# A change to a kernel

A Trainium2 kernel in raw Bass. Each change is traced through the code before it is run; then its result is given, and at the end why.

## The inputs

From the reference program:

~~~python
D_MODEL = 1024
BATCH = 1
SEQ = 1024
DEPTH = 1
MIX_WIDTH = D_MODEL
GLA_WIDTH = MIX_WIDTH // 2
POOL_WIDTH = MIX_WIDTH - GLA_WIDTH
GLA_HEADS = 4
GLA_DV = GLA_WIDTH // GLA_HEADS
GLA_DK = GLA_DV // 2
GLA_KEY_WIDTH = GLA_HEADS * GLA_DK
GLA_GATE_RANK = 16
GLA_TAU = 16.0
GLA_CHUNK = 64
POOL_WINDOWS = (2, 4, 8, 16)
POOL_GROUPS = len(POOL_WINDOWS)
POOL_GROUP_WIDTH = POOL_WIDTH // POOL_GROUPS
PEER_HEADS = 8
PEER_NKEYS = 128
PEER_EXPERTS = PEER_NKEYS * PEER_NKEYS
PEER_QDIM = 256
PEER_HALF = PEER_QDIM // 2
PEER_TOPK = 16
PEER_TOKEN_BLOCK = 128
N_MOD = 6
EPS = 1e-6
IN_SIZES = (GLA_KEY_WIDTH, GLA_KEY_WIDTH, GLA_WIDTH, GLA_WIDTH, GLA_GATE_RANK, GLA_GATE_RANK, POOL_WIDTH)
IN_COLS = sum(IN_SIZES)
IN_SPLITS = tuple(int(s) for s in np.cumsum(IN_SIZES)[:-1])
kernel_name = "hybrid_gla_pool_peer_encoder_layer"
_drawn_inputs = setup_inputs
def setup_inputs(seed: int = 0) -> dict:
    key = jax.random.key(seed)
    ks = jax.random.split(key, 24)
    L, D = DEPTH, D_MODEL
    f32 = jnp.float32
    def nrm(k, shape, scale):
        return jax.random.normal(k, shape, f32) * scale
    def gain(k, shape):
        return 1.0 + 0.01 * jax.random.normal(k, shape, f32)
    return {
        "x": jax.random.normal(ks[0], (BATCH, SEQ, D), f32),
        "c": jax.random.normal(ks[1], (BATCH, D), f32),
        "w_mod": nrm(ks[2], (L, D, N_MOD * D), 0.5 * D ** -0.5),
        "b_mod": nrm(ks[3], (L, N_MOD * D), 0.01),
        "g_pre_mix": gain(ks[4], (L, D)),
        "g_post_mix": gain(ks[5], (L, D)),
        "w_in": nrm(ks[6], (L, D, IN_COLS), D ** -0.5),
        "w_alpha_f": nrm(ks[7], (L, GLA_GATE_RANK, GLA_KEY_WIDTH), GLA_GATE_RANK ** -0.5),
        "b_alpha_f": nrm(ks[8], (L, GLA_KEY_WIDTH), 0.01),
        "w_alpha_b": nrm(ks[9], (L, GLA_GATE_RANK, GLA_KEY_WIDTH), GLA_GATE_RANK ** -0.5),
        "b_alpha_b": nrm(ks[10], (L, GLA_KEY_WIDTH), 0.01),
        "g_gla_head": gain(ks[11], (L, GLA_WIDTH)),
        "w_pool": nrm(ks[12], (L, POOL_GROUPS, POOL_GROUP_WIDTH, POOL_GROUP_WIDTH), POOL_GROUP_WIDTH ** -0.5),
        "pool_scale": gain(ks[13], (L, POOL_WIDTH)),
        "w_out": nrm(ks[14], (L, MIX_WIDTH, D), MIX_WIDTH ** -0.5),
        "g_pre_ffn": gain(ks[15], (L, D)),
        "g_post_ffn": gain(ks[16], (L, D)),
        "w_peer_q": nrm(ks[17], (L, D, PEER_HEADS * PEER_QDIM), D ** -0.5),
        "peer_sub_keys": nrm(ks[18], (L, PEER_HEADS, 2, PEER_NKEYS, PEER_HALF), PEER_HALF ** -0.5),
        "peer_u": nrm(ks[19], (L, PEER_EXPERTS, D), D ** -0.5),
        "peer_v": nrm(ks[20], (L, PEER_EXPERTS, D), PEER_HEADS ** -0.5),
    }
def setup_inputs(seed=0):
    import zlib
    import numpy as np
    out = dict(_drawn_inputs(seed))
    spreads = {}
    factors = {'g_pre_mix': 2.835,
     'g_post_mix': 3.119,
     'b_alpha_f': 7.443,
     'b_alpha_b': 6.528,
     'g_gla_head': 4.303,
     'pool_scale': 3.539,
     'g_post_ffn': 8.0}
    for name, (base, spread) in spreads.items():
        noise = np.random.default_rng([zlib.crc32(name.encode()), seed]).standard_normal(out[name].shape)
        drawn = base * np.exp(spread * noise) if base else spread * noise
        out[name] = jnp.asarray(drawn.astype(out[name].dtype))
    for name, factor in factors.items():
        out[name] = (out[name] * factor).astype(out[name].dtype)
    return out
~~~

## The kernel

This version passes the check below. Parts that the changes do not touch are left out, as marked.

~~~python
from contextlib import ExitStack
import numpy as np
import concourse.bass as bass
from concourse import mybir
F32 = mybir.dt.float32
F32R = mybir.dt.float32r
U32 = mybir.dt.uint32
ALU = mybir.AluOpType
ACT = mybir.ActivationFunctionType
AX = mybir.AxisListType.X
P = 128
D = 1024
S = 1024
# ... lines 14 to 18 left out
GLA_HEADS, GLA_DK, GLA_DV = 4, 64, 128
PAIRS = GLA_HEADS // 2
CHUNK = 64
NCHUNK = S // CHUNK
TAU = 16.0
# ... lines 24 to 26 left out
HEADS, NKEYS, TOPK = 8, 128, 16
QTILES = 2 * HEADS
# ... lines 29 to 100 left out
def modulate_transposed(g, tag, xn, hf, tp, scale, shift, sems, act, dve, pe):
# ... lines 102 to 109 left out
    if act is not None:
        for k in range(KC):
# ... lines 112 to 114 left out
            act.activation(hf[k % 2][:], tp[k % 2][:], ACT.Identity, bias=shift[:, k:k + 1],
                           scale=scale[:, k:k + 1]).then_inc(s_hf, 1)
# ... lines 117 to 122 left out
def mod_column(g, dve, col, w):
    return dve.scalar_tensor_tensor(w, w, 1.0, g.silu_row[:], ALU.mult, ALU.mult, accum_out=g.mod[:, bass.ds(col, 1)])
def modulation(g):
# ... lines 126 to 144 left out
    with nc.psum_tensor("tp_a0", [P, S], F32) as tp0, nc.psum_tensor("tp_a1", [P, S], F32) as tp1, nc.Block() as block:
# ... lines 146 to 160 left out
        def _(act):
# ... lines 162 to 170 left out
            act.activation(g.rstd[:, 0:TT], g.ssq[:, 0:TT], ACT.Sqrt, scale=1.0 / D, bias=g.eps[:]).then_inc(root_ready, 1)
# ... lines 172 to 177 left out
        def _(dve):
# ... lines 179 to 182 left out
            for t in range(TT):
                last = dve.tensor_scalar(x[:, t, :], x[:, t, :], g.rstd[:, t:t + 1], None, ALU.mult)
# ... lines 185 to 193 left out
            dve.scalar_tensor_tensor(g.scale1[:], g.mod[:, KC:2 * KC], 1.0, g.vec("g_pre_mix"), ALU.add, ALU.mult)\
# ... lines 195 to 207 left out
def projections(g):
# ... lines 209 to 235 left out
    with nc.psum_tensor("acc_b0", [P, S], F32) as acc0, nc.psum_tensor("acc_b1", [P, S], F32) as acc1, \
# ... lines 237 to 258 left out
        def _(act):
# ... lines 260 to 279 left out
            def pool_group_out(n):
                act.wait_ge(pool_mm, n + 1)
                act.activation(g.z[:, 8 + n, :], acc[0][:], ACT.Copy, scale=g.vec("pool_scale")[:, n:n + 1])\
# ... lines 283 to 290 left out
        def _(dve):
# ... lines 292 to 313 left out
            dve.scalar_tensor_tensor(g.scale2[:], g.mod[:, 4 * KC:5 * KC], 1.0, g.vec("g_pre_ffn"), ALU.add, ALU.mult)
            dve.tensor_tensor(g.gate_cols[:, 0:KC], g.mod[:, 2 * KC:3 * KC], g.vec("g_post_mix"), ALU.mult)
            dve.tensor_tensor(g.gate_cols[:, KC:], g.mod[:, 5 * KC:6 * KC], g.vec("g_post_ffn"), ALU.mult)
# ... lines 317 to 323 left out
            def pool_group(n, w):
# ... lines 325 to 338 left out
                dve.scalar_tensor_tensor(pooled[:], body, 1.0 / w, p, ALU.mult, ALU.subtract)
                for e in range(2):
                    cols = slice(0, PAD) if e == 0 else slice(S - PAD, S)
                    dve.tensor_tensor(edge_tmp[:, e * PAD:(e + 1) * PAD], src[:, PAD + cols.start:PAD + cols.stop],
                                      edges[:, n, e * PAD:(e + 1) * PAD], ALU.mult)
# ... lines 344 to 384 left out
                    tile_product(pe, acc[s], w_hi[s], w_lo[s], g.a_hi, g.a_lo).then_inc(tile_done, 1)
            pe.wait_ge(lo_ready, QKRP + 1)
            tile_product(pe, acc[0], w_hi[0], w_lo[0], g.a_hi, g.a_lo).then_inc(tile_done, 1)
            pe.wait_ge(lo_ready, QKRP + 1 + VP)
            pe.wait_ge(tile_out, QKRP)
            for t in range(TT):
                if t >= 2:
                    pe.wait_ge(v_out, t - 1)
                if t in POOL_AT:
                    pool_product(POOL_AT[t])
                if t in ROWS_AT:
                    make_rows(ROWS_AT[t])
                dst = acc[1][:, (t % 2) * HALF:(t % 2 + 1) * HALF]
                for k in range(KC):
                    ah, al = g.a_hi[:, k, t * P:(t + 1) * P], g.a_lo[:, k, t * P:(t + 1) * P]
                    pe.matmul(dst, ah, wv_hi[:, k, :], start=k == 0, stop=False)
                    pe.matmul(dst, ah, wv_lo[:, k, :], start=False, stop=False)
                    last = pe.matmul(dst, al, wv_hi[:, k, :], start=False, stop=k == KC - 1)
                last.then_inc(v_done, 1)
            pool_product(3)
            make_rows(3)
def decays(g):
    nc, i, sem = g.nc, g.i, g.sem
    reset = g.at("reset", 68, [P, S])
    la = g.at("la", 72, [P, PAIRS, S])
    prefix = g.at("prefix", 80, [P, PAIRS, S])
    tail = g.at("tail", 88, [P, PAIRS, S])
    e_q = g.at("e_q", 96, [P, PAIRS, S])
    e_inv = g.at("e_inv", 104, [P, PAIRS, S])
    e_end = g.at("e_end", 112, [P, PAIRS, S])
    g.q_dec = [g.at(f"q_dec{d}", (187, 144)[d], [P, PAIRS, S]) for d in range(2)]
    g.k_inv = [g.at(f"k_inv{d}", 128 + 24 * d, [P, PAIRS, S]) for d in range(2)]
    g.k_end = [g.at(f"k_end{d}", 136 + 24 * d, [P, PAIRS, S]) for d in range(2)]
    g.gamma = g.at("gamma", 168, [P, 2, PAIRS, NCHUNK])
    soft = [g.at(f"softplus{n}", 169 + 8 * n, [P, PAIRS, S]) for n in range(2)]
    w_alpha = g.at("w_alpha", 185, [P, GLA_HEADS * GLA_DK])
    consts_in, weights_in = sem("reset_in"), sem("small_w_in")
    logits, logit_out, ln_ready, scan_ready, tail_ready, exps_ready, k_end_done = (sem(n) for n in (
        "logits", "logit_out", "ln_ready", "scan_ready", "tail_ready", "exps_ready", "k_end_done"))
    with ExitStack() as banks:
        lps = [banks.enter_context(nc.psum_tensor(f"logit{n}", [P, S], F32)) for n in range(PAIRS)]
        block = banks.enter_context(nc.Block())
        flat = lambda a: a[:].rearrange("p a b -> p (a b)")
        chunks = lambda a, pair: a[:, pair, :].rearrange("p (n c) -> p n c", c=CHUNK)
        last_of = lambda a, pair: chunks(a, pair)[:, :, CHUNK - 1:CHUNK]
        @block.sync
        def _(sp):
            sp.dma_start(w_alpha[:], i["w_alpha"]).then_inc(weights_in, 16)
            sp.dma_start(reset[:], i["reset"]).then_inc(consts_in, 16)
        @block.tensor
        def _(pe):
            pe.wait_ge(weights_in, 16)
            for d in range(2):
                if d:
                    pe.wait_ge(logit_out, 1)
                rows = slice(64 * d, 64 * d + RANK)
                for pair in range(PAIRS):
                    for half in range(2):
                        cols = slice(half * HALF, (half + 1) * HALF)
                        last = pe.matmul(lps[pair][:, cols], w_alpha[rows, pair * P:(pair + 1) * P], g.za[rows, cols],
                                         start=True, stop=True)
                last.then_inc(logits, 1)
        @block.scalar
        def _(act):
            def softplus(d):
                act.wait_ge(logit_out, d + 1)
                if d:
                    act.wait_ge(scan_ready, d)
                act.activation(flat(soft[0]), flat(la), ACT.Abs)
                act.drain()
                act.activation(flat(soft[0]), flat(soft[0]), ACT.Exp, scale=-1.0)
                act.drain()
                act.activation(flat(soft[1]), flat(soft[0]), ACT.Ln, bias=1.0).then_inc(ln_ready, 1)
            softplus(0)
            for d in range(2):
                act.wait_ge(scan_ready, d + 1)
                for pair in range(PAIRS):
                    act.activation(g.gamma[:, d, pair, :], last_of(prefix, pair).squeeze(2), ACT.Exp, scale=1.0 / TAU)
                act.wait_ge(tail_ready, d + 1)
                b = prefix if d == 0 else e_end
# ... lines 465 to 479 stand in the diff
                bias = g.vec("b_alpha_f" if d == 0 else "b_alpha_b")
                dve.wait_ge(logits, d + 1)
                for pair in range(PAIRS):
                    last = dve.tensor_scalar(la[:, pair, :], lps[pair][:], bias[:, pair:pair + 1], None, ALU.add)
                last.then_inc(logit_out, 1)
            logit(0)
            dve.wait_ge(consts_in, 16)
            for d in range(2):
                dve.wait_ge(logit_out, d + 1)
                dve.wait_ge(ln_ready, d + 1)
                dve.scalar_tensor_tensor(flat(la), flat(la), 0.0, flat(soft[1]), ALU.min, ALU.subtract)
                dve.drain()
                for pair in range(PAIRS):
                    last = dve.tensor_tensor_scan(prefix[:, pair, :], reset[:], la[:, pair, :], 0.0, ALU.mult, ALU.add)
                last.then_inc(scan_ready, 1)
                dve.drain()
                for pair in range(PAIRS):
                    total = last_of(prefix, pair).to_broadcast([P, NCHUNK, CHUNK])
# ... lines 498 to 503 stand in the diff
                        last = dve.tensor_tensor(chunks(e_end, pair), total, chunks(tail, pair), ALU.subtract)
                last.then_inc(tail_ready, 1)
                if d == 0:
                    logit(1)
                q, k = g.z[:, 0:2, :].rearrange("p a b -> p (a b)"), g.z[:, 2:4, :].rearrange("p a b -> p (a b)")
                dve.wait_ge(exps_ready, 3 * d + 1)
                dve.scalar_tensor_tensor(flat(g.q_dec[d]), q, GLA_DK ** -0.5, flat(e_q), ALU.mult, ALU.mult)
# ... lines 511 to 516 stand in the diff
    k_tok = [g.at(f"k_tok{d}", 68 + 8 * d, [P, TT, PAIRS * P]) for d in range(2)]
    state = g.at("state", 84, [P, 2, PAIRS, NCHUNK, GLA_DV])
    scores = [g.at(f"scores{n}", 169 + 0.5 * n, [P, P]) for n in range(4)]
    kt_ps, kt_out, upd_ps, upd_done, sc_ps, sc_out, o_ps_done, o_out = (sem(n) for n in (
        "kt_ps", "kt_out", "upd_ps", "upd_done", "sc_ps", "sc_out", "o_done", "o_out"))
    o_ssq, o_root, o_rstd = sem("o_ssq"), sem("o_root"), sem("o_rstd")
    junk = g.at("junk_o", 172, [P, GLA_DV])
    g.wo_raw = [g.at(f"wo_raw{s}", kb, [P, D]) for s, kb in enumerate((48, 116, 120, 124))]
    g.wo_in = [sem(f"wo_in{s}") for s in range(WO_RING)]
    steps = NCHUNK - 1
    with ExitStack() as banks:
        bank = lambda name: banks.enter_context(nc.psum_tensor(name, [P, 4, P], F32))
        tr = [bank(f"tr{n}") for n in range(2)]
        upd = [[bank(f"upd{d}{n}") for n in range(2)] for d in range(2)]
        ops = upd
        sps = [bank(f"sps{n}") for n in range(2)]
        block = banks.enter_context(nc.Block())
        groups = [(d, pair, q) for d in range(2) for pair in range(PAIRS) for q in range(TT // 4)]
        chunk_at = lambda d, n: n if d == 0 else NCHUNK - 1 - n
        @block.sync
        def _(sp):
            for n in range(WO_RING):
                sp.dma_start(g.wo_raw[n][:], i["w_out"][:, MIX_ORDER[n], :]).then_inc(g.wo_in[n], 16)
        @block.tensor
        def _(pe):
            for n, (d, pair, q) in enumerate(groups):
                if n >= 2:
                    pe.wait_ge(kt_out, n - 1)
                for t in range(4):
                    cols = slice((4 * q + t) * P, (4 * q + t + 1) * P)
                    last = pe.transpose(tr[n % 2][:, t, :], g.k_end[d][:, pair, cols], g.ident)
                last.then_inc(kt_ps, 1)
            pe.wait_ge(kt_out, len(groups))
            for n in range(steps):
                if n >= 2:
                    pe.wait_ge(upd_done, n - 1)
                for d in range(2):
                    c = chunk_at(d, n)
                    rows = slice(CHUNK * (c % 2), CHUNK * (c % 2) + CHUNK)
                    for pair in range(PAIRS):
                        for h in range(2):
                            head = 2 * pair + h
                            last = pe.matmul(upd[d][n % 2][h * GLA_DK:(h + 1) * GLA_DK, pair, :],
                                             k_tok[d][rows, c // 2, pair * P + h * GLA_DK:pair * P + (h + 1) * GLA_DK],
                                             g.v[rows, c // 2, head * GLA_DV:(head + 1) * GLA_DV], start=True, stop=True)
                last.then_inc(upd_ps, 1)
            def score(n):
                t, head = n // GLA_HEADS, n % GLA_HEADS
                pair, keys = head // 2, slice(GLA_DK * (head % 2), GLA_DK * (head % 2 + 1))
                cols = slice(t * P, (t + 1) * P)
                if n >= 2:
                    pe.wait_ge(sc_out, n - 1)
                for d in range(2):
                    last = pe.matmul(sps[n % 2][:, d, :], g.k_inv[d][keys, pair, cols], g.q_dec[d][keys, pair, cols],
                                     start=True, stop=True)
                last.then_inc(sc_ps, 1)
            score(0)
            for n in range(TT * GLA_HEADS):
                t, head = n // GLA_HEADS, n % GLA_HEADS
                pair, keys = head // 2, slice(GLA_DK * (head % 2), GLA_DK * (head % 2 + 1))
                if n + 1 < TT * GLA_HEADS:
                    score(n + 1)
                pe.wait_ge(sc_out, n + 1)
                if head == 0 and t >= 2:
                    pe.wait_ge(o_out, t - 1)
                if n == 0:
                    pe.wait_ge(upd_done, steps)
                cols = slice(head * GLA_DV, (head + 1) * GLA_DV)
                dst = ops[t % 2][head % 2][:, pair, :]
                pe.matmul(dst, scores[n % 4][:], g.v[:, t, cols], start=True, stop=False)
                for half in range(2):
                    c = 2 * t + half
                    rows = slice(CHUNK * half, CHUNK * (half + 1))
                    for d in range(2):
                        last = pe.matmul(dst[rows, :], g.q_dec[d][keys, pair, c * CHUNK:(c + 1) * CHUNK],
                                         state[keys, d, pair, c, :], start=False, stop=d == 1)
                if head == GLA_HEADS - 1:
                    last.then_inc(o_ps_done, 1)
        @block.vector
        def _(dve):
# ... lines 597 to 604 left out
            for n in range(steps):
                dve.wait_ge(upd_ps, n + 1)
                for d in range(2):
                    c, nxt = chunk_at(d, n), chunk_at(d, n + 1)
                    for pair in range(PAIRS):
                        last = dve.scalar_tensor_tensor(state[:, d, pair, nxt, :], state[:, d, pair, c, :],
                                                        g.gamma[:, d, pair, c:c + 1], upd[d][n % 2][:, pair, :],
                                                        ALU.mult, ALU.add)
# ... lines 613 to 627 left out
        def _(act):
            for t in range(TT):
# ... lines 630 to 638 left out
                act.activation(g.rstd[:, cols], g.ssq[:, cols], ACT.Sqrt, scale=1.0 / GLA_DV, bias=g.eps[:]).then_inc(o_root, 1)
                act.wait_ge(o_rstd, t + 1)
                for head in range(GLA_HEADS):
                    n = t * GLA_HEADS + head
                    last = act.activation(g.o[:, t, head * GLA_DV:(head + 1) * GLA_DV], ops[t % 2][head % 2][:, head // 2, :],
                                          ACT.Copy, scale=g.rstd[:, n:n + 1])
# ... lines 645 to 647 left out
def mix_out(g):
# ... lines 649 to 667 left out
    with ExitStack() as banks:
# ... lines 669 to 671 left out
        flat = lambda a: a[:].rearrange("p a b -> p (a b)")
# ... lines 673 to 701 left out
        def _(act):
# ... lines 703 to 708 left out
            def modulate(t):
# ... lines 710 to 712 left out
                for k in range(KC):
                    last = act.activation(hf[t % 2][:, k, :], otp[t % 2][:, k, :], ACT.Identity,
                                          bias=g.mod[:, 3 * KC + k:3 * KC + k + 1], scale=g.scale2[:, k:k + 1])
# ... lines 716 to 718 left out
            for t in range(TT):
# ... lines 720 to 722 left out
                act.activation(g.rstd[:, 2 * t:2 * t + 1], g.ssq[:, 2 * t:2 * t + 1], ACT.Sqrt, scale=1.0 / D,
# ... lines 724 to 727 left out
                act.activation(g.rstd[:, 2 * t + 1:2 * t + 2], g.ssq[:, 2 * t + 1:2 * t + 2], ACT.Sqrt, scale=1.0 / D,
# ... lines 729 to 735 left out
        def _(dve):
            for k in range(GLA_HEADS):
                dve.wait_ge(ot_ps, k + 1)
                dve.scalar_tensor_tensor(mf[k][:], flat(otp[k % 2]), g.vec("g_gla_head")[:, k:k + 1], g.z[:, 4 + k, :],
                                         ALU.mult, ALU.mult).then_inc(mf_ready, 1)
# ... lines 741 to 750 left out
            for t in range(TT):
# ... lines 752 to 754 left out
                dve.scalar_tensor_tensor(junk_v[:], mps[t % 2][:], g.rstd[:, 2 * t:2 * t + 1], g.gate_rows[:, 0, :],
                                         ALU.mult, ALU.mult)
# ... lines 757 to 764 left out
                dve.tensor_scalar(xn[t % 2][:], xt[t % 2][:], g.rstd[:, 2 * t + 1:2 * t + 2], None, ALU.mult)\
# ... lines 766 to 846 left out
def topk_head(g, dve, h, topk_done):
    flat = lambda a: a.rearrange("p a b -> p (a b)")
# ... lines 849 to 863 left out
    cand, rest = flat(g.cand[:]), flat(g.cand_rest[:])
# ... lines 865 to 881 left out
    dve.tensor_tensor(g.match[:], g.match[:], g.idx[:].unsqueeze(2).to_broadcast(full), ALU.mult)
# ... lines 883 to 885 left out
def finish_topk(g, dve, n, shifted, exps, slots_ready):
# ... lines 887 to 894 left out
    dve.tensor_tensor(g.gates[:], g.gates[:], g.norm[:].unsqueeze(2).to_broadcast([P, HEADS, TOPK]), ALU.mult)\
       .then_inc(slots_ready, 1)
def retrieval_scores(g):
# ... lines 898 to 900 left out
    keys = g.at("keys", 8, [P, QTILES, NKEYS])
# ... lines 902 to 915 left out
    with ExitStack() as banks:
# ... lines 917 to 920 left out
        def _(sp):
            sp.dma_start(keys[:], i["keys"]).then_inc(keys_in, 16)
# ... lines 923 to 977 left out
        def _(pe):
# ... lines 979 to 981 left out
            def score(n, s):
                pe.wait_ge(q_out, n + 1)
                for t in range(TT):
                    last = pe.matmul(sps[s][:, t, :], q[s][:, t * P:(t + 1) * P], keys[:, bass.ds(n, 1), :],
# ... lines 986 to 1019 left out
def expert_sweep_1(g):
# ... lines 1021 to 1038 left out
    with ExitStack() as banks:
# ... lines 1040 to 1094 left out
        def _(pool):
            def step(j, h, half, b, topk, more, switch, opening=False):
                for u in range(2):
                    pool.wait_ge(eq_ready, 2 * b + u + 1)
                    for part in (1, 0):
                        gate = g.slots[:, 2 + part, bass.ds(h * TOK + u * TOK // 2, TOK // 2)]
                        last = pool.tensor_tensor(onehot_2[u][:, :, part, :], onehot_2[u][:, :, 0, :].bitcast(F32),
                                                  gate.unsqueeze(2).to_broadcast([P, TOK // 2, NKEYS]), ALU.mult)
# ... lines 1103 to 1105 left out
        def _(act):
# ... lines 1107 to 1110 left out
            act.activation(g.gates[:], g.gates[:], ACT.Exp).then_inc(g.exps, 1)
            def step(j, h, half, b, topk, more, switch, opening=False):
                for s in range(2):
# ... lines 1114 to 1122 left out
                    if switch and s == 0:
                        act.wait_ge(g.shifted, j + 2)
                        act.activation(g.gates[:], g.gates[:], ACT.Exp).then_inc(g.exps, 1)
# ... lines 1126 to 1179 left out
        def _(pe):
            flat = lambda a: a.rearrange("p a b -> p (a b)")
            def transpose_slots():
                for n, src in enumerate((flat(g.chosen[:, 0]), flat(g.chosen[:, 1]), flat(g.gates[:]))):
# ... lines 1184 to 1205 left out
def expert_sweep_2(g):
# ... lines 1207 to 1222 left out
    with ExitStack() as banks:
# ... lines 1224 to 1258 left out
        def _(act):
# ... lines 1260 to 1266 left out
            def finish(r, t):
# ... lines 1268 to 1276 left out
                act.activation(g.rstd[:, n:n + 1], g.ssq[:, n:n + 1], ACT.Sqrt, scale=1.0 / D, bias=g.eps[:]).then_inc(y_root, 1)
# ... lines 1278 to 1290 left out
        def _(dve):
            def prepare(m, s, turn, gate_turn):
# ... lines 1293 to 1296 left out
                dve.tensor_tensor(cf[s % 2][:].rearrange("p (j t) -> p j t", t=GTOK), gates,
                                  at[s % RING][:].rearrange("p (j t) -> p j t", t=GTOK), ALU.mult).then_inc(cf_r, 1)
# ... lines 1299 to 1302 left out
            def finish(r, t):
# ... lines 1304 to 1307 left out
                dve.scalar_tensor_tensor(y[:, t, :], y[:, t, :], g.rstd[:, n:n + 1], g.gate_rows[:, 1, :],
                                         ALU.mult, ALU.mult).then_inc(y_scaled, 1)
# ... lines 1310 to 1350 left out
def lay_out(a):
# ... lines 1352 to 1370 left out
    return {
# ... lines 1372 to 1385 left out
        "keys": f(one["peer_sub_keys"].reshape(QTILES, NKEYS, P).transpose(2, 0, 1)),
# ... lines 1387 to 1399 left out
~~~

## The check

Each version is built for the chip and then run in the instruction-level simulator with its race detector on. The run must end, and the outputs must be finite and agree with the reference within bounds. A version can fail by a data race, a semaphore race, a deadlock, NaN or inf, wrong values, a read of memory that it has not written, or a refusal by the build. The simulator fills memory that was never written with NaN and refuses most reads of bytes that still belong to an earlier tile.

## Change 1, to the kernel above

~~~diff
--- before.py
+++ after.py
@@ -465,15 +465,14 @@
                 act.activation(flat(e_q), flat(b), ACT.Exp, scale=1.0 / TAU).then_inc(exps_ready, 1)
                 act.activation(flat(e_inv), flat(b), ACT.Exp, scale=-1.0 / TAU).then_inc(exps_ready, 1)
                 act.drain()
-                act.activation(flat(e_end), flat(tail), ACT.Exp, scale=1.0 / TAU).then_inc(exps_ready, 1)
                 if d == 0:
                     softplus(1)
+                act.activation(flat(e_end), flat(tail), ACT.Exp, scale=1.0 / TAU).then_inc(exps_ready, 1)
         @block.gpsimd
         def _(pool):
-            for d in range(2):
-                k = g.z[:, 2:4, :].rearrange("p a b -> p (a b)")
-                pool.wait_ge(exps_ready, 3 * d + 3)
-                pool.tensor_tensor(flat(g.k_end[d]), k, flat(e_end), ALU.mult).then_inc(k_end_done, 1)
+            pool.wait_ge(exps_ready, 3)
+            keys = g.z[:, 2:4, :].rearrange("p a b -> p (a b)")
+            pool.tensor_tensor(flat(g.k_end[0]), keys, flat(e_end), ALU.mult).then_inc(k_end_done, 1)
         @block.vector
         def _(dve):
             def logit(d):
@@ -498,6 +497,7 @@
                     if d == 0:
                         last = dve.tensor_tensor(chunks(tail, pair), total, chunks(prefix, pair), ALU.subtract)
                     else:
+                        dve.wait_ge(exps_ready, 3)
                         dve.tensor_tensor(tail[:, pair, :], prefix[:, pair, :], la[:, pair, :], ALU.subtract)
                         dve.wait_ge(k_end_done, 1)
                         dve.drain()
@@ -511,6 +511,8 @@
                 dve.wait_ge(exps_ready, 3 * d + 2)
                 dve.tensor_tensor(flat(g.k_inv[d]), k, flat(e_inv), ALU.mult)
                 dve.drain()
+            dve.wait_ge(exps_ready, 6)
+            dve.tensor_tensor(flat(g.k_end[1]), k, flat(e_end), ALU.mult)
 def attention(g):
     nc, i, sem = g.nc, g.i, g.sem
     g.o = g.at("o", 0, [P, TT, GLA_HEADS * GLA_DV])
~~~

### Trace

1. The hunks, in order.
   - ACT: for d=0 the `e_end` Exp, with its third `exps_ready` increment, moves behind `softplus(1)`. For d=1 its place is unchanged.
   - Pool: the loop becomes one product, `k_end[0]`. It waits for `exps_ready` 3 and raises `k_end_done` to 1.
   - DVE: `dve.wait_ge(exps_ready, 3)` is added before the `tail` write, for d=1 only.
   - DVE: after the loop come `wait_ge(exps_ready, 6)` and the product into `g.k_end[1]`.

2. ACT by hand.
   - `softplus(0)` ends with `ln_ready` at 1.
   - d=0 waits for `scan_ready` 1, writes gamma, waits for `tail_ready` 1, then gives `exps_ready` 1 (e_q) and 2 (e_inv), and drains.
   - `softplus(1)` waits for `logit_out` 2 and `scan_ready` 1, and gives `ln_ready` 2. Then `e_end` gives `exps_ready` 3.
   - d=1 waits for `scan_ready` 2 and `tail_ready` 2, then gives 4, 5 and 6.

3. Can the new order form a cycle?
   - ACT needs `logit_out` 2 before it can give `exps_ready` 3. DVE issues `logit(1)` right after `tail_ready` 1, before any wait on `exps_ready`.
   - `logit(1)` needs `logits` 2, which PE gives after `logit_out` 1.
   - DVE then passes waits 1 and 2, passes `ln_ready` 2, gives `scan_ready` 2, and meets the new wait for 3. ACT reaches 3 using only `logit_out` 2 and `scan_ready` 1.
   - Pool passes at 3 and gives `k_end_done` 1; DVE continues to `tail_ready` 2.
   - The final wait for 6 equals two trips of three increments, and ACT needs nothing from DVE after `tail_ready` 2. There is no cycle.

4. Is `tail` overwritten while ACT still reads it?
   - Previously `ln_ready` 2 came behind the d=0 `e_end` Exp, so it covered that read. Now `ln_ready` 2 precedes the Exp and covers nothing of it.
   - The d=1 write `dve.tensor_tensor(tail[:, pair, :], ...)` is preceded by `dve.wait_ge(exps_ready, 3)`, whose third increment sits on the reading Exp itself. That line closes it, for pair 0 and, repeated, for pair 1.

5. Other buffers that leaned on the old order.
   - `prefix`: the d=1 scan overwrites what e_q, e_inv and gamma read. DVE has waited for `exps_ready` 2, and `ln_ready` 2 also follows ACT's drain. Closed.
   - `la`: `softplus(1)` reads it through Abs. The next DVE write is behind `ln_ready` 2.
   - `soft[1]`: the second Ln overwrites what the d=0 `scalar_tensor_tensor` read. DVE drains after that read, and ACT waits for `scan_ready` 1.
   - `soft[0]`: the first Ln's read precedes ACT's drain in the d=0 trip, and the new Abs follows it.
   - `e_q`, `e_inv`: their d=1 writes wait for `tail_ready` 2, behind DVE's drain after `k_inv[0]`.

6. `e_end` has more users.
   - ACT writes it (3), Pool reads it, and `k_end_done` 1 lets DVE write `total - tail`. `tail_ready` 2 lets ACT read it as `b`; ACT drains, then writes `exp(tail)` with increment 6.
   - DVE's late product waits for 6, so it reads the exponential and not the exponent. DVE's own d=1 writes to `e_end` come before that.
   - The moved Exp has the second Ln in front of it, but touches `tail` and `e_end`, not `soft`. No drain is missing.

7. Can a wait be met by the wrong increments? `exps_ready` rises only from ACT. Pool's wait for 3 cannot be overtaken by 4, because 4 needs `tail_ready` 2, which needs `k_end_done` 1. `k_end_done` now ends at 1, and its one printed waiter asks for 1. Closed.

8. The new DVE product.
   - `k` is the Python name bound in the last loop trip, `g.z[:, 2:4, :]` flattened. `keys` on Pool is the same slice. The output is `[P, 2048]` fp32 at 160 to 168 KiB.
   - Neighbours are `k_inv1` at 152 to 160 and gamma at 168, so nothing overlaps. All operands are in SBUF and start at partition 0, which the Trainium skill's VectorE page finds free of the quadrant hazard.
   - Values equal the removed Pool product: k times exp(tail/TAU).

9. Is the last product complete before `attention` reads it?
   - No drain or increment follows it. PE transposes `g.k_end[1]`, and SP's DMA into `wo_raw1` at 116 KiB reuses bytes of `e_end` (112 to 120), with no semaphore from `decays`.
   - The order must come from the end of `nc.Block()`. In the earlier version Pool's last product carried `k_end_done` 2, which no printed line awaited, and fed the same readers, so block exit already ordered an unawaited engine. The exit code is not printed, so a small doubt remains for DVE.

10. Weighing: every edge lost by the move is replaced. The riskiest access is the d=1 write of `tail`, closed by `dve.wait_ge(exps_ready, 3)`. The late read of `e_end` is closed by the wait for 6. The residual risk is the block boundary. The forecast is a pass.

Verdict before the run: it passes the check (chance of passing: 92 in 100).

### Result

The version passed the check.

## Why change 1 passed

A near version failed with a data race:

~~~text
RaceCondition: Single-core race (core 0)
WRITE(tail_1067) without proper synchronization with prior op READ(tail_1067) which is Activation instruction #72, but this WRITE is only synchronized with Activation instructions through #71.
Prior Instruction I-1120 : ACT Activation out=[dt.float32@e_end_1070_set:[[2048, 128], [1, 2048]]] in=[dt.float32@tail_1067_set:[[2048, 128], [1, 2048]], 0, 0.0625, 0] func=ActivationFunctionType.Exp  update:S[exps_ready]++1
Current Instruction I-1163 : DVE TensorTensor out=[dt.float32@tail_1067_set:[[2048, 128], [1, 1024]]] in=[dt.float32@prefix_1066_set:[[2048, 128], [1, 1024]], dt.float32@la_1065_set:[[2048, 128], [1, 1024]]] op=AluOpType.subtract 
~~~

From that version to this one:

~~~diff
--- before.py
+++ after.py
@@ -498,4 +498,5 @@
                         last = dve.tensor_tensor(chunks(tail, pair), total, chunks(prefix, pair), ALU.subtract)
                     else:
+                        dve.wait_ge(exps_ready, 3)
                         dve.tensor_tensor(tail[:, pair, :], prefix[:, pair, :], la[:, pair, :], ALU.subtract)
                         dve.wait_ge(k_end_done, 1)
~~~

The riskiest point is the reuse of `tail`. The d=0 `act.activation(flat(e_end), flat(tail), ACT.Exp, ...)` now stands behind `softplus(1)`, so `ln_ready` 2, raised by the second Ln, no longer covers that read. Without another wait, DVE could pass `ln_ready` 2, scan, and overwrite `tail` with `prefix - la` while ACT still reads it. `dve.wait_ge(exps_ready, 3)` stops this: the third increment sits on the reading Exp.

The near version differs only in lacking that line. Its message names the pair: the WRITE of `tail_1067` by I-1163 (DVE subtract, 1024 elements per partition) against the READ by I-1120 (the Exp with scale 0.0625, updating `exps_ready`). The write was synchronized only through Activation #71, while the read is #72. #71 is likely the second Ln. `k_end_done` 1, which does depend on the Exp, is awaited only after the write.

The rule, from the message and the code, is that, inside one block, a write must wait on something raised by, or after the completion of, another engine's last read of the old bytes. Before the change, `ln_ready` 2 did this, because the Exp preceded `softplus(1)` and its drains.

The late `k_end[1]` product reads `e_end` behind `exps_ready` 6, so it sees the exponential. A wrong result on a chip from the near version was not run.

The trace in hindsight. The forecast was right. Step 4 decided it: the moved read loses `ln_ready` 2 as cover, and the new wait for `exps_ready` 3 replaces it. Recounted: increments 1 to 3 for d=0 and 4 to 6 for d=1; `k_end[1]` at 160 to 168 KiB; `k_inv1` at 152 to 160; `wo_raw1` at 116 to 120, inside `e_end` at 112 to 120. Step 9 rested on unprinted block-exit behaviour, inferred from the earlier version's unawaited `k_end_done` 2. The pass settles that doubt for the simulator; on a chip it is not run.

To carry over. When, inside one block, an engine's read is moved behind the increment that used to cover it, find the next writer of those bytes on another engine and check that it waits, before the write, on an increment raised by the read itself or by a later compute instruction or drain of that engine, or on one that depends on these.
